# A change to a kernel

A Trainium2 kernel in Tile. Each change is traced through the code before it is run; then its result is given, and at the end why.

## The inputs

From the reference program:

~~~python
D_MODEL = 1024
BATCH = 1
SEQ = 256
DEPTH = 1
ATT_Q_HEADS = 8
ATT_KV_HEADS = 2
ATT_HEAD_DIM = 64
WINDOW = 128
ATT_BLOCK = 128
GLA_HEADS = 4
GLA_DK = 64
GLA_DV = 128
GLA_GATE_RANK = 16
GLA_GATE_NORMALIZER = 16.0
GLA_CHUNK = 64
N_EXPERTS = 32
TOP_K = 4
D_EXPERT = 1024
SWIGLU_LIMIT = 7.0
SWIGLU_ALPHA = 1.702
MOE_BLOCK = 128
NORM_EPS = 1e-6
ATT_WIDTH = ATT_Q_HEADS * ATT_HEAD_DIM
ATT_KV_WIDTH = ATT_KV_HEADS * ATT_HEAD_DIM
GLA_K_WIDTH = GLA_HEADS * GLA_DK
GLA_V_WIDTH = GLA_HEADS * GLA_DV
MIX_WIDTH = ATT_WIDTH + GLA_V_WIDTH
IN_SPLITS = (ATT_WIDTH, ATT_KV_WIDTH, ATT_KV_WIDTH, GLA_K_WIDTH, GLA_K_WIDTH, GLA_V_WIDTH, GLA_V_WIDTH, GLA_GATE_RANK)
IN_WIDTH = 2 * ATT_WIDTH + 2 * ATT_KV_WIDTH + 2 * GLA_K_WIDTH + 2 * GLA_V_WIDTH + GLA_GATE_RANK - ATT_WIDTH
D_FF = 2816
A_HEADS = 8
A_HEAD_DIM = 64
A_WIDTH = A_HEADS * A_HEAD_DIM
MOBA_BLOCK = 256
MOBA_TOPK = 3
Q_CHUNK = 64
G_GROUPS = 8
G_CHUNK = 128
G_WIDTH = 512
G_GROUP_DIM = G_WIDTH // G_GROUPS
def setup_inputs(seed=0):
    out = dict(first_inputs(seed))
    for name, value in second_inputs(seed + 1).items():
        if name != "x":
            out[name + "_2"] = value
    return out
def setup_inputs(seed=0):
    import zlib
    import numpy as np
    out = dict(_drawn_inputs(seed))
    spreads = {}
    factors = {'g_post_mix': 4.626,
     'g_post_ffn': 8.0,
     'g_gla_norm': 2.715,
     'sinks': 4.359,
     'b_router': 3.606,
     'b_mlp1': 7.807,
     'b_mlp2': 8.0,
     'ffn1_norm_2': 2.792,
     'mix_norm_2': 2.812,
     'gmlp_ln_g_2': 8.0,
     'gmlp_ln_b_2': 45.82,
     'gmlp_b_s_2': 3.798,
     'b_gate_2': 8.0,
     'ffn2_norm_2': 3.149}
    for name, (base, spread) in spreads.items():
        noise = np.random.default_rng([zlib.crc32(name.encode()), seed]).standard_normal(out[name].shape)
        drawn = base * np.exp(spread * noise) if base else spread * noise
        out[name] = __import__('jax').numpy.asarray(drawn.astype(out[name].dtype))
    for name, factor in factors.items():
        out[name] = (out[name] * factor).astype(out[name].dtype)
    return out
~~~

## The kernel

This version passes the check below. Parts that the changes do not touch are left out, as marked.

~~~python
from contextlib import ExitStack
import numpy as np
import concourse.bass as bass
import concourse.tile as tile
from concourse import mybir
from concourse.bass import ds
from concourse._compat import with_exitstack
F32 = mybir.dt.float32
F32R = mybir.dt.float32r
BF16 = mybir.dt.bfloat16
I32 = mybir.dt.int32
U32 = mybir.dt.uint32
AF = mybir.ActivationFunctionType
OP = mybir.AluOpType
AX = mybir.AxisListType
ET = mybir.EngineType
T = 256
D = 1024
KD = D // 128
NE = 32
# ... lines 21 to 27 left out
NA = 4
# ... lines 29 to 36 left out
def body(ctx: ExitStack, tc: tile.TileContext, I, out, dbg=None, n_experts=NE):
# ... lines 38 to 42 left out
    const = ctx.enter_context(tc.tile_pool(name="const", bufs=1))
    xpool = ctx.enter_context(tc.tile_pool(name="xres", bufs=1))
    ring = ctx.enter_context(tc.tile_pool(name="ring", bufs=1))
    rst = ctx.enter_context(ExitStack())
    mconst = rst.enter_context(tc.tile_pool(name="mconst", bufs=1))
    b13 = mconst.tile([128, 2 * D], BF16, name="b13")
    oh3 = mconst.tile([128, NE], BF16, name="oh3")
    b2 = mconst.tile([128, D // 4], F32, name="b2")
    S1 = ctx.enter_context(ExitStack())
    h1 = S1.enter_context(tc.tile_pool(name="h1", bufs=1))
    Y = S1.enter_context(tc.tile_pool(name="proj", bufs=1))
    S2 = ctx.enter_context(ExitStack())
    E = S2.enter_context(tc.tile_pool(name="early", bufs=1))
# ... lines 56 to 61 left out
    def acc(name):
        return psA.tile([128, 512], F32, name=name, tag="acc")
    def wps(name):
        if len(banks) == 1:
            return banks["w"].tile([128, 512], F32, name=name, tag="w")
        tags = banks["tags"]
        tags.append(tags.pop(0))
        return banks["w"].tile([128, 512], F32, name=name, tag=tags[-1], bufs=1)
    chunks = []
    state = {"loaded": 0}
    slots = [(ring, f"chunk{i}", 10 ** 9) for i in range(NA)]
# ... lines 73 to 75 left out
    tiles = {}
    where = {}
    def add(key, *parts):
        where[key] = len(chunks)
        chunks.append(parts)
    def load_more():
        while state["loaded"] < len(chunks) and slots:
            i = state["loaded"]
            s = slots.pop(0)
            if i >= s[2]:
                continue
            t = s[0].tile([128, 2048], F32, name="chunk", tag=s[1], bufs=1)
            tiles[i] = t
            slot_of[i] = s
            for view, src in chunks[i]:
                nc.sync.dma_start(view(t), src)
            state["loaded"] += 1
            for _ in range(small_at.get(i, 0)):
                if small:
                    nc.sync.dma_start(*small.pop(0))
# ... lines 96 to 100 left out
    def more_slots(stack, name, n, limit, side="left"):
# ... lines 102 to 126 left out
        for _ in range(n):
# ... lines 128 to 160 left out
    x_tok = xpool.tile([128, 2, D], F32, name="x_tok", tag="xa")
# ... lines 162 to 169 left out
    row = {}
    r = 0
    for name, n in names:
        row[name] = r
# ... lines 174 to 178 left out
        small.append((t, bass.AP(tensor=src.tensor, offset=src.offset, ap=[[0, 128], [1, n]])))
# ... lines 180 to 197 left out
    ident = const.tile([128, 128], F32, name="ident")
# ... lines 199 to 205 left out
    nc.gpsimd.affine_select(ident, ones, pat, OP.is_equal, 0.0, base=0, channel_multiplier=-1)
    nc.gpsimd.affine_select(upper, ones, pat, OP.is_ge, 0.0, base=0, channel_multiplier=-1)
# ... lines 208 to 234 left out
    def iota(name, n, base, mult=0):
# ... lines 236 to 244 left out
    def transpose(dst, src):
        nc.tensor.transpose(dst, src, ident)
    def split(pool, src, shape, name, tag, bufs, hi_view=None):
        hi = pool.tile(shape, F32R, name=name + "h", tag=tag + "h", bufs=bufs)
        lo = pool.tile(shape, F32R, name=name + "l", tag=tag + "l", bufs=bufs)
        nc.scalar.activation(hi, src, AF.Copy)
        nc.vector.tensor_tensor(lo, src, hi.bitcast(F32), op=OP.subtract)
        return hi, lo
    def mm3(ps, wl, xl, nk, first=True, k0=0):
# ... lines 254 to 264 left out
        for _ in range(3):
# ... lines 266 to 271 left out
    def sqrt_table():
        nc.scalar.activation(eps_t[:, 1:2], eps_t[:, 0:1], AF.Sqrt)
    def rsqrt_of(pool, ss, n, scale):
# ... lines 275 to 277 left out
        nc.scalar.activation(y, ss, AF.Sqrt, scale=scale, bias=eps_t[:, 0:1])
        nc.vector.tensor_scalar(v, ss, scale, EPS, op0=OP.mult, op1=OP.add)
# ... lines 280 to 282 left out
        nc.vector.scalar_tensor_tensor(y, a, 1.5, y, op0=OP.add, op1=OP.mult)
        return y
    ssum = const.tile([128, 2, 2, 2], F32, name="ssum")
    def token_rstd(pool, i):
# ... lines 287 to 294 stand in the diff
                self.p = self.ps("st")
            g = c % 4
            nc.tensor.matmul(self.p[32 * g:32 * g + 32, :T], avg[:, 0:32], square, start=(c < 4), stop=(c >= 4),
                             tile_position=(0, 32 * g), skip_group_check=True)
        def part_out(self):
            self.part = self.pool.tile([128, T], F32, name="part", tag="part", bufs=1)
            nc.vector.tensor_copy(self.part, self.p[:, :T])
        def tokens(self):
            pool = self.pool
            if self.part is None:
                self.part_out()
            q = self.ps("st2")
            for b in range(2):
                nc.tensor.matmul(q[:, b:b + 1], self.part[:, b * 128:(b + 1) * 128], over32[:, 0:1], start=(b == 0),
                                 stop=(b == 1), skip_group_check=True)
            v = pool.tile([128, 2], F32, name="var", tag="var", bufs=1)
            nc.vector.tensor_scalar(v, q[:, 0:2], EPS, None, op0=OP.add)
            self.y = rsqrt(pool, v, 2, "rsq")
            return self.y
        def rows(self):
            u = self.ps("st3")
            for b in range(2):
# ... lines 317 to 322 stand in the diff
            o = banks[c // 2][:, (c % 2) * 256:(c % 2) * 256 + 256]
            cs = slice(c * 128, (c + 1) * 128)
            f = first and c % 2 == 0
            for a, b in ((wh[:, cs], xh), (wh[:, cs], xl), (wl[:, cs], xh)):
                nc.tensor.matmul(o, a, b, start=f, stop=False, skip_group_check=True)
# ... lines 328 to 331 left out
    class Units:
        def __init__(self, pool, bufs, ahead, high=0):
            self.pool, self.bufs, self.ahead, self.high = pool, bufs, ahead, high
            self.items, self.got = [], {}
            self.highs = self.lows = 0
        def plan(self, key, view, last, spec=None):
            self.items.append((key, view, last, spec))
        def high_to(self, n):
            while self.highs < min(n, len(self.items)):
# ... lines 341 to 343 left out
                hi = self.pool.tile([128, 1024], F32R, name="uh", tag="uh", bufs=self.bufs)
# ... lines 345 to 347 left out
        def emit_to(self, n):
            while self.lows < min(n, len(self.items)):
                key, view, last, spec = self.items[self.lows]
                self.high_to(self.lows + 1)
                hi = self.got[self.lows]
                lo = self.pool.tile([128, 1024], F32R, name="ul", tag="ul", bufs=self.bufs)
                vh, vl = (hi, lo) if spec is None else (spec(hi), spec(lo))
                nc.vector.tensor_tensor(vl, view(raw(key)), vh.bitcast(F32), op=OP.subtract)
                self.got[self.lows] = (hi, lo)
                self.lows += 1
                if last:
                    done(key)
        def get(self, i):
            self.high_to(i + 1 + self.ahead + self.high)
            self.emit_to(i + 1 + self.ahead)
# ... lines 363 to 368 left out
    class Stats:
        def __init__(self, pool, ps):
            self.pool, self.ps = pool, ps
            self.sq = pool.tile([128, KD, T], F32, name="sq", tag="sq", bufs=1)
        def square(self, c, x):
            nc.scalar.activation(self.sq[:, c:c + 2, :], x, AF.Square)
        def add(self):
            self.r = Rstd(self.pool, self.ps)
            for c in range(KD):
                self.r.add(c, self.sq[:, c, :])
        def part_out(self):
            self.r.part_out()
        def tokens(self):
            return self.r.tokens()
# ... lines 383 to 403 stand in the diff
                st.square(c, self.x[:, c:c + 2, :])
    def later(g):
        yield
        yield from g
    class Pipe:
        def __init__(self):
            self.steps = []
        def start(self, g):
            if next(g, self) is not self:
                self.steps.append(g)
        def tick(self):
            self.steps = [g for g in self.steps if next(g, self) is not self]
# ... lines 416 to 418 left out
    class Attention:
        def __init__(self, pool, bank, qT, kT, v, mask, scale, sink, hi, lo):
            self.pool, self.bank, self.qT, self.kT, self.v, self.mask = pool, bank, qT, kT, v, mask
            self.scale, self.sink, self.hi, self.lo = scale, sink, hi, lo
        def step(self, i):
            pool, qT, kT = self.pool, self.qT, self.kT(i)
            ps = [self.bank("sc0"), self.bank("sc1")]
            for s in range(2):
                r = slice(64 * s, 64 * s + 64)
                nc.tensor.matmul(ps[s][:, 128:384], qT[r, i, 128:256], kT[r, :], start=True, stop=False,
                                 skip_group_check=True)
                nc.tensor.matmul(ps[s][:, 0:128], qT[r, i, 0:128], kT[r, 0:128], start=False, stop=False,
                                 skip_group_check=True)
                nc.tensor.matmul(ps[s][:, 0:384], ident_b, self.mask, start=False, stop=True, skip_group_check=True)
            yield
            S = pool.tile([128, 2, 384], F32, name="S", tag="S", bufs=2)
            st = pool.tile([128, 5, 2, 2], F32, name="attst", tag="attst", bufs=2)
            m, nm, l, es, rl = (st[:, q] for q in range(5))
            parts = [(h, b, sl) for h in range(2) for b, sl in ((0, slice(0, 128)), (1, slice(128, 384)))]
# ... lines 438 to 450 left out
            for h, b, sl in parts:
                nc.scalar.activation(S[:, h, sl], ps[h][:, sl], AF.Exp, bias=nm[:, b, h:h + 1],
                                     scale=0.125 if self.scale is None else self.scale[:, b:b + 1],
                                     accum_out=l[:, b, h:h + 1])
# ... lines 455 to 459 left out
            for h, b, sl in parts:
                nc.scalar.activation(S[:, h, sl], S[:, h, sl], AF.Copy, scale=rl[:, b, h:h + 1])
            yield
            PT = pool.tile([128, 2, 3, 128], F32, name="PT", tag="PT", bufs=1)
            for h in range(2):
                pt = wps("ptp")
                for s in range(3):
                    transpose(pt[:, s * 128:(s + 1) * 128], S[:, h, s * 128:(s + 1) * 128])
                nc.scalar.activation(PT[:, h], pt[:, :384].rearrange("p (s q) -> p s q", s=3), AF.Copy)
            yield
            po = self.bank("pvo")
            for b in range(2):
                for s in range(2):
                    o = po[64 * s:64 * s + 64, :]
                    v = self.v(i, s, b)
                    if b == 0:
                        nc.tensor.matmul(o[:, 0:256], v, PT[:, s, 0:2, :], start=True, stop=False, skip_group_check=True)
                    else:
                        nc.tensor.matmul(o[:, 128:256], v, PT[:, s, 2, :], start=False, stop=True,
                                         skip_group_check=True)
# ... lines 480 to 485 stand in the diff
    lbias = const.tile([128, NE], F32, name="lbias")
    xT = xpool.tile([128, KD, T], F32, name="xT", tag="xb")
    def whole(j):
        return lambda t: t.rearrange("p (k n) -> p k n", n=256)[:, :, j * 128:(j + 1) * 128]
# ... lines 490 to 493 left out
    with ExitStack() as ph:
        P = ph.enter_context(tc.tile_pool(name="pre", bufs=1, side="right"))
# ... lines 496 to 498 left out
        S0 = ph.enter_context(ExitStack())
        h1h = h1.tile([128, KD, T], F32R, name="h1h")
        h1l = h1.tile([128, KD, T], F32R, name="h1l")
        sq = E.tile([128, KD, T], F32, name="sq")
        p = acc("cp")
        nc.tensor.transpose(p[:, 0:32], cvec, ident[0:32, 0:32])
# ... lines 505 to 511 left out
        ps = [wps("xp") for _ in range(4)]
# ... lines 513 to 543 left out
        U = Units(Y, 3, 2)
# ... lines 545 to 553 left out
        st = Rstd(E, acc)
# ... lines 555 to 561 left out
        rs = st.rows()
        xn = sq
# ... lines 564 to 591 left out
        Z = S0.enter_context(tc.tile_pool(name="att", bufs=1, side="right"))
# ... lines 593 to 600 left out
        bps = wps
# ... lines 602 to 688 left out
        def gla_scale():
# ... lines 690 to 695 left out
            for n in range(len(work) + 2):
# ... lines 697 to 699 left out
                if 1 <= n <= len(work):
                    _, _, a, b = work[n - 1]
                    nc.scalar.activation(ts[n - 1], a if b is None else ts[n - 1], AF.Exp)
                if n < len(work):
                    _, _, a, b = work[n]
                    ts.append(Z.tile([128, 8, 64], F32, name="gexp", tag="gexp", bufs=2))
# ... lines 706 to 724 left out
        def gla_states():
            for n in range(3):
                pkv = bps("pkv")
                r = slice(64 * (n % 2), 64 * (n % 2) + 64)
                for j in range(2):
                    nc.tensor.matmul(pkv[:, j * 256:(j + 1) * 256], kdt[r, n // 2, j, :],
                                     gv[r, n // 2, j * 256:(j + 1) * 256], start=(j == 0), stop=False,
                                     skip_group_check=True)
# ... lines 733 to 743 left out
        def gla_out():
            for b in range(2):
# ... lines 746 to 758 left out
                scr = Z.tile([128, 4, 128], F32, name="scr", tag="gexp", bufs=2)
                nc.scalar.activation(scr, po.rearrange("p (h v) -> p h v", h=4), AF.Square, scale=128.0 ** -0.5)
                nc.vector.tensor_reduce(ss[:, b * 4:b * 4 + 4], scr, axis=AX.X, op=OP.add)
# ... lines 762 to 769 left out
        def gla_end(h):
            pt = bps("ot")
# ... lines 772 to 774 left out
            of = Z.tile([128, T], F32, name="of", tag="of", bufs=4)
            nc.vector.scalar_tensor_tensor(of, pt[:, :T], 0.5, sgT[:, h, :], op0=OP.mult, op1=OP.mult)
            nc.scalar.activation(mixh[:, 4 + h, :], of, AF.Copy)
            yield
            nc.vector.tensor_tensor(mixl[:, 4 + h, :], of, mixh[:, 4 + h, :].bitcast(F32), op=OP.subtract)
        gs1 = P.tile([128, D], F32, name="gs1")
# ... lines 781 to 793 stand in the diff
            nc.vector.tensor_tensor(w_rt, w_rt, gs[:, 2, :][:, :, None].to_broadcast([128, KD, NE]), op=OP.mult)
            yield
        def both(*steps):
            for g in steps:
                yield from g
# ... lines 799 to 847 left out
        Y = S3.enter_context(tc.tile_pool(name="wout", bufs=1, side="right"))
        more_slots(rst, "ringb", NB, state["moe_end"])
        U = Units(Y, 3, 1)
# ... lines 851 to 853 left out
        parts = ((0, 0), (1, 0), (0, 1), (1, 1))
        y_ps = [acc("y") for _ in parts]
        def out_k(k, w, n):
            b, h = parts[n]
            t, cs = slice(b * 128, (b + 1) * 128), slice(h * 512, (h + 1) * 512)
            for i, (x, v) in enumerate(((mixh, w[0]), (mixl, w[0]), (mixh, w[1]))):
                nc.tensor.matmul(y_ps[n], x[:, k, t], v[:, cs], start=(k + i == 0), stop=(k + i == 9),
                                 skip_group_check=True)
# ... lines 862 to 877 left out
        def squares(i, x, n):
            b, h = parts[n]
            sq = P.tile([128, 512], F32, name="sq1", tag="ms", bufs=1)
            nc.scalar.activation(sq, x, AF.Square, accum_out=ssum[:, i, h, b:b + 1])
# ... lines 882 to 891 left out
        for n, (b, h) in enumerate(parts):
            xv = x_tok[:, b, h * 512:(h + 1) * 512]
# ... lines 894 to 896 left out
    def vcol(name):
        return lambda c: vT[:, row[name] + c:row[name] + c + 1]
    order = {}
    seq1, seq2 = [], []
    def plan_block():
        def reg(name):
            order[name] = len(U.items)
        def plan_ffn(n, seq):
# ... lines 905 to 909 left out
            for kind, f in seq:
                p, a = divmod(f, 2)
                if kind == "gu":
                    for s in ("g", "u"):
                        reg((s, n, f))
                        U.plan((s, n, p), whole(a), a == 1, k128)
                else:
                    reg(("d", n, f))
                    U.plan(("d", n, p), (lambda a: lambda t: t[:, a * 1024:(a + 1) * 1024])(a), a == 1)
        plan_ffn(1, seq1)
        for s, js in (("in2", IN2), ("gate", range(8))):
            for j in js:
                for a in range(2):
                    reg((s, j, a))
                    U.plan((s, j), whole(a), a == 1, k128)
        for j in range(2):
            for a in range(2):
                for s in ("ba", "bg"):
                    reg((s, j, a))
                    U.plan((s, j), (lambda a: lambda t: t.rearrange("p (k n) -> p k n", n=512)[:, :, a * 256:(a + 1) * 256])(a),
                           a == 1, lambda t: t.rearrange("p (k n) -> p k n", n=256))
        for j in range(4):
            for a in range(2):
# ... lines 933 to 942 stand in the diff
            s = F.tile([128, T], F32, name="fs", tag="fs", bufs=2)
            for a0, a1 in halves:
                p = gups[f][a0][:, a0 * T:a1 * T].rearrange("p (a t) -> p a t", t=T)
                nc.vector.tensor_tensor(gu[:, a0:a1, :], p,
                                        rs[:, None, :].to_broadcast([128, a1 - a0, T]), op=OP.mult)
                if a0 == 0:
                    nc.scalar.activation(s, gu[:, 0, :], AF.Sigmoid)
                    nc.vector.tensor_tensor(s, gu[:, 0, :], s, op=OP.mult)
                if a1 == 1:
                    yield
            nc.vector.tensor_tensor(s, gu[:, 1, :], s, op=OP.mult)
            sp[f] = split(F, s, [128, T], "sp", "sp", n + 1)
            yield
        for kind, f in seq:
            if kind == "gu":
                last = f == NF - 1
                gups[f] = [wps("gu")] * 2
# ... lines 960 to 966 stand in the diff
                if f == 1:
                    rs = st.rows_sb()
                    next(act(0))
                g = act(f, ((0, 1), (1, 2)) if last else ((0, 2),))
                if last:
# ... lines 972 to 992 stand in the diff
                cs = slice(2 * b, 2 * b + 2)
                nc.vector.scalar_tensor_tensor(x_out[:, cs, :], dps[b].rearrange("p (a t) -> p a t", a=2), 0.5,
                                               x[:, cs, :], op0=OP.mult, op1=OP.add)
                out.high(2 * b, 2 * b + 2)
            if b:
                out.low(2 * b - 2, 2 * b)
        return out
    with ExitStack() as ph:
        P = ph.enter_context(tc.tile_pool(name="moe", bufs=1, side="right"))
        more_slots(rst, "ringd", ND, state["moe_end"])
        hth = P.tile([128, 2, D], F32R, name="hth")
        htl = P.tile([128, 2, D], F32R, name="htl")
        q1 = P.tile([128, 2, NE], F32, name="q1")
        gt2 = P.tile([128, 2, NE, 2], F32, name="gt2")
        for b in range(2):
            nc.gpsimd.tensor_copy(gt2[:, b, :, 0], tokid[:, b:b + 1].to_broadcast([128, NE]))
# ... lines 1009 to 1015 left out
        def gather_rows(sel, w):
            ps = []
            for q in range(2):
                p = wps("xrp")
                f = True
                for b in range(2):
                    for h in (hth, htl):
                        nc.tensor.matmul(p[0:w, :], sel[:, b], h[:, b, q * 512:(q + 1) * 512], start=f, stop=False,
                                         skip_group_check=True)
# ... lines 1025 to 1027 left out
        def gather_half(ps, q, w, xg, tag="xr"):
# ... lines 1029 to 1033 left out
            for c in range(4 * q, 4 * q + 2):
                nc.scalar.activation(xg[:, c, 0:w], p[:, (c - 4 * q) * w:(c - 4 * q + 1) * w], AF.Identity,
                                     scale=gs[:, 2, c:c + 1], bias=modT[:, 24 + c:25 + c])
# ... lines 1037 to 1041 left out
        def gather(sel, w, xg, tags=("xr", "xr")):
# ... lines 1043 to 1052 left out
            return P.tile([128, KD, group_size(gi) * CAP], F32, name="xg", tag="xg", bufs=2)
        strict = P.tile([128, 128], BF16, name="strict")
        nc.gpsimd.affine_select(strict, ones, pat, OP.is_gt, 0.0, base=0, channel_multiplier=-1)
        ones_b = P.tile([128, 128], BF16, name="ones_b")
        nc.gpsimd.memset(ones_b, 1.0)
        x1 = xpool.tile([128, KD, T], F32, name="x1", tag="xb")
        pts = [acc("ht") for _ in range(4)]
        pl = wps("pl")
        for h in range(2):
            for b in range(2):
                for c in range(4 * h, 4 * h + 4):
                    transpose(pts[c // 2][:, (c % 2) * 256 + b * 128:(c % 2) * 256 + b * 128 + 128],
                              x_tok[:, b, c * 128:(c + 1) * 128])
            nc.scalar.activation(x1[:, 4 * h:4 * h + 2, :], pts[2 * h].rearrange("p (a t) -> p a t", a=2), AF.Copy)
            nc.vector.tensor_copy(x1[:, 4 * h + 2:4 * h + 4, :], pts[2 * h + 1].rearrange("p (a t) -> p a t", a=2))
            if h == 0:
                yt = token_rstd(P, 1)
        for c in range(KD):
            g = c % 4
            nc.tensor.matmul(pl[32 * g:32 * g + 32, :T], w_rt[:, c, :], x1[:, c, :], start=(c < 4), stop=(c >= 4),
                             tile_position=(0, 32 * g), skip_group_check=True)
        lpart = P.tile([128, T], F32, name="lpart", tag="og")
        nc.scalar.activation(lpart, pl[:, :T], AF.Copy)
        pl = wps("pl2")
        for b in range(2):
# ... lines 1078 to 1083 stand in the diff
                                           op0=OP.mult, op1=OP.add)
        dump("logits", rt)
        for b, h in parts:
            hs = slice(h * 512, (h + 1) * 512)
            nc.scalar.activation(hth[:, b, hs], x_tok[:, b, hs], AF.Copy, scale=yt[:, b:b + 1])
        def low(n):
            b, h = parts[n]
            hs = slice(h * 512, (h + 1) * 512)
            nc.vector.scalar_tensor_tensor(htl[:, b, hs], x_tok[:, b, hs], yt[:, b:b + 1], hth[:, b, hs].bitcast(F32),
                                           op0=OP.mult, op1=OP.subtract)
# ... lines 1094 to 1103 left out
        for b in range(2):
            nc.vector.tensor_tensor(oh[:, b], iota_e[:, None, :].to_broadcast([128, 4, NE]),
                                    if8[:, b, 0:4][:, :, None].to_broadcast([128, 4, NE]), op=OP.is_equal)
# ... lines 1107 to 1109 left out
        pp = wps("pp")
        nc.tensor.matmul(pp[:, 0:32], strict, M[:, 0, :], start=True, stop=False, skip_group_check=True)
        nc.tensor.matmul(pp[:, 32:64], ones_b, M[:, 0, :], start=False, stop=False, skip_group_check=True)
        nc.tensor.matmul(pp[:, 32:64], strict, M[:, 1, :], start=False, stop=False, skip_group_check=True)
        nc.tensor.matmul(pp[:, 64:96], ones_b, M[:, 0, :], start=False, stop=False, skip_group_check=True)
        nc.tensor.matmul(pp[:, 64:96], ones_b, M[:, 1, :], start=False, stop=True, skip_group_check=True)
        low(0)
        low(1)
# ... lines 1118 to 1120 left out
        nc.vector.tensor_scalar(nit, pp[:, 64:96], float(MORE - 1 - CAP), None, op0=OP.add)
        nc.vector.tensor_scalar(nit, nit, MORE.bit_length() - 1, None, op0=OP.arith_shift_right)
        nc.vector.tensor_scalar(nit, nit, 0.0, None, op0=OP.max)
        low(2)
        low(3)
# ... lines 1126 to 1133 stand in the diff
        nc.scalar.activation(ex, ex, AF.Exp)
        og = P.tile([128, 2, 4, NE], F32, name="og", tag="og")
        nc.vector.tensor_reduce(es[:, 0, :], ex, axis=AX.X, op=OP.add)
        nc.vector.reciprocal(es[:, 1, :], es[:, 0, :])
        nc.vector.tensor_tensor(ex, ex, es[:, 1, :][:, :, None].to_broadcast([128, 2, 4]), op=OP.mult)
        for b in range(2):
            nc.vector.tensor_tensor(og[:, b], oh[:, b], ex[:, b, :][:, :, None].to_broadcast([128, 4, NE]), op=OP.mult)
            nc.vector.tensor_reduce(gt2[:, b, :, 1], og[:, b].rearrange("p k e -> p e k"), axis=AX.X, op=OP.add)
        gd = P.tile([128, 2, 4, NE], F32, name="gd")
        gT = P.tile([128, T], F32, name="gT")
        nc.vector.tensor_copy(gd, gt2[:, :, None, :, 1].to_broadcast([128, 2, 4, NE]))
        SW.close()
        MW = ph.enter_context(ExitStack())
# ... lines 1147 to 1154 stand in the diff
                for c in range(128 // w):
                    nc.tensor.matmul(pm[w * c:w * c + w, 0:2], sel[:, b, :].bitcast(F32), gt2[:, b, e, :],
                                     start=(b == 0), stop=(b == 1), skip_group_check=True, tile_position=(0, w * c))
            nc.vector.tensor_copy(tg, pm[:, 0:2])
            nc.vector.tensor_scalar(sg, iota_t, pm[:, 0:1], None, op0=OP.is_equal)
# ... lines 1160 to 1162 left out
        def up_start(us, w, e):
            for u, i, c in blocks(us, w):
                nc.tensor.matmul(u, oh3[:, e:e + 1].to_broadcast([128, w]), b13[:, i * 512:(i + 1) * 512], start=True,
                                 stop=False, skip_group_check=True, tile_position=(0, c))
        def glu(us, a_sb, rs=(0,)):
            for r in rs:
# ... lines 1169 to 1178 left out
        def turn(a_sb, rs, aT, pt):
            for r in rs:
                for h in range(2):
                    transpose(pt[:, (2 * r + h) * 128:(2 * r + h + 1) * 128], a_sb[:, r, h * 128:(h + 1) * 128])
                nc.scalar.activation(aT[:, r * 256:(r + 1) * 256], pt[:, r * 256:(r + 1) * 256], AF.Copy)
        def down_q(yp, w, wt, q, aT, part=None):
            n = 128 // w
            m = D // n
            r, c = divmod(q, n)
            for h in range(2):
                a = aT[:, (2 * r + h) * 128 + c * w:(2 * r + h) * 128 + (c + 1) * w]
                for d in range(n):
                    o = h * D + d * m
                    if part is not None:
# ... lines 1193 to 1195 left out
                    nc.tensor.matmul(yp[w * d:w * d + w, 0:m], a, wt[:, o:o + m],
                                     start=(q + h == 0), stop=(q + h == 4), skip_group_check=True,
                                     tile_position=(0, w * d))
        def rows_out(yp, w, tg):
            m = w * D // 128
            yh = P.tile([128, m], F32R, name="yh", tag="yh", bufs=1)
            yl = P.tile([128, m], F32R, name="yl", tag="yl", bufs=1)
            nc.scalar.activation(yh, yp[:, 0:m], AF.Copy, scale=tg[:, 1:2])
# ... lines 1204 to 1215 stand in the diff
        ax = P.tile([128, 1, 256], F32, name="ax")
        xgx = P.tile([128, KD, MORE], F32, name="xgx", tag="og")
        vx = P.tile([128, 512], F32, name="vx")
        def next_slots(e, done):
# ... lines 1220 to 1223 left out
        def further(e):
# ... lines 1225 to 1234 left out
            us = [wps("v")]
            up_start(us, MORE, e)
            for k in range(KD):
                for u, i, c in blocks(us, MORE):
                    nc.tensor.matmul(u, xgx[:, k, :], load(("m1", e, k), i), start=False, stop=(k == KD - 1),
                                     skip_group_check=True, tile_position=(0, c))
# ... lines 1241 to 1250 left out
        for e in range(n_experts):
            gi, j = divmod(e, GB)
            look = j == 0 and gi + 1 < ng
            sel, xg = cur
# ... lines 1255 to 1257 left out
            def up(i, ks, us=us, xg=xg, e=e, j=j):
                for k in ks:
                    for u, n, c in blocks(us, CAP)[2 * i:2 * i + 2]:
                        nc.tensor.matmul(u, xg[:, k, j * CAP:(j + 1) * CAP], raw(("m1", e, k))[:, n * 512:(n + 1) * 512],
                                         start=False, stop=(k == KD - 1), skip_group_check=True, tile_position=(0, c))
# ... lines 1263 to 1266 left out
            if late is not None:
# ... lines 1268 to 1271 left out
                nxg = group_tile(gi + 1)
                ahead = nsel, nxg
                gather_half(xrs, 0, w, nxg)
            up(0, (3,))
# ... lines 1276 to 1281 stand in the diff
                if 0 in ks:
                    up_start(vs, MORE, e)
                for k in ks:
                    for u, n, c in blocks(vs, MORE):
                        nc.tensor.matmul(u, xgx[:, k, :], raw(("m1", e, k))[:, n * 512:(n + 1) * 512], start=(k == 4),
                                         stop=(k % 4 == 3), skip_group_check=True, tile_position=(0, c))
                return vs[0]
            with tc.If(more > 0):
                next_slots(e, CAP)
                nc.scalar.activation(vx, up_more(range(4)), AF.Copy)
# ... lines 1292 to 1296 left out
            up(1, range(5, KD))
            if late is None:
                pt = wps("gtp")
                for b in range(2):
# ... lines 1301 to 1310 stand in the diff
            tg = P.tile([128, 2], F32, name="tg", tag="tg", bufs=1)
            sg = P.tile([128, T], F32R, name="sg", tag="sg", bufs=1)
            glu(us, a_sb)
            with tc.If(more > 0):
                nc.vector.tensor_tensor(vx, vx, up_more(range(4, KD)), op=OP.add)
# ... lines 1316 to 1318 left out
            slots_of(e, sel[:, :, j], CAP, tg, sg)
            pt = wps("apt")
            turn(a_sb, (0,), aT, pt)
            glu(us, a_sb, (1,))
            yp = wps("yp")
# ... lines 1324 to 1328 left out
            with tc.If(more > 0):
                aTx = P.tile([128, 256], F32, name="aTx", tag="s", bufs=1)
                turn(ax, (0,), aTx, wps("apt"))
                yx = wps("yp")
# ... lines 1333 to 1341 left out
            late = rows_out(yp, CAP, tg), CAP, sg
# ... lines 1343 to 1345 left out
        del banks["tags"]
        banks["w"] = ctx.enter_context(tc.tile_pool(name="psV", bufs=4, space=bass.MemoryType.PSUM))
        rst.close()
        B = ctx.enter_context(tc.tile_pool(name="blk2", bufs=1))
# ... lines 1350 to 1381 stand in the diff
        Q = mx.enter_context(tc.tile_pool(name="mix2", bufs=1, side="right"))
        ath = Q.tile([128, 4, T], F32R, name="ath")
        atl = Q.tile([128, 4, T], F32R, name="atl")
        gmh = Q.tile([128, 4, T], F32R, name="gmh")
# ... lines 1386 to 1389 left out
        m2 = mx.enter_context(ExitStack())
        W = m2.enter_context(tc.tile_pool(name="mix2a", bufs=1, side="right"))
# ... lines 1392 to 1394 left out
        m3 = m2.enter_context(ExitStack())
        W3 = m3.enter_context(tc.tile_pool(name="mix2b", bufs=1, side="right"))
# ... lines 1397 to 1405 left out
        def turned(src, dst, scale=None):
# ... lines 1407 to 1478 left out
        st = Stats(B, acc)
        rs = None
        held = []
        for n, j in enumerate(IN2):
            ps = wps("z2")
            for a in range(2):
# ... lines 1485 to 1494 left out
                elif 2 * n + a == 2:
                    rs = st.rows_sb()
# ... lines 1497 to 1537 left out
        W = mx.enter_context(tc.tile_pool(name="mix2d", bufs=1, side="right"))
        mgh = W.tile([128, KD, T], F32R, name="mgh")
        mgl = W.tile([128, KD, T], F32R, name="mgl")
        def merged(c, ps):
# ... lines 1542 to 1545 left out
            nc.scalar.activation(mgh[:, c, :], g[:, 0, :], AF.Copy)
            yield
            nc.vector.tensor_tensor(mgl[:, c, :], g[:, 0, :], mgh[:, c, :].bitcast(F32), op=OP.subtract)
        for j in range(2):
            for a in range(2):
                ua, ug = (U.get(order[(s, j, a)]) for s in ("ba", "bg"))
                for o in range(2):
                    ps = wps("br")
                    mm3(ps[:, 0:T], pair(ua, 256, o * 128), (ath, atl), 4)
                    mm3(ps[:, T:2 * T], pair(ug, 256, o * 128), (gmh, gml), 4, first=False)
# ... lines 1556 to 1562 stand in the diff
                c = 2 * j + a
                ps = wps("o2")
                mm3(ps[:, :T], pair(U.get(order[("out2", j, a)])), (mgh, mgl), KD)
                nc.vector.scalar_tensor_tensor(x4[:, c, :], ps[:, :T], 0.5, x3[:, c, :], op0=OP.mult, op1=OP.add)
                xn.high(c, c + 1)
                if c:
# ... lines 1569 to 1575 stand in the diff
        b, h = parts[n]
        return b, h, slice(h * 512, (h + 1) * 512)
    def turn_x4(f):
        if f == 0:
            t = B.tile([128, D], F32, name="fgain", tag="sq", bufs=1)
            g = I["final_norm_2"]
            nc.gpsimd.dma_start(t, bass.AP(tensor=g.tensor, offset=g.offset, ap=[[0, 128], [1, D]]))
            fg.append(t)
        elif f < 5:
            b, h, cs = part(f - 1)
            pt = wps("x4t")
            for c in range(4):
                transpose(pt[:, c * 128:(c + 1) * 128], x4[:, 4 * h + c, b * 128:(b + 1) * 128])
            nc.scalar.activation(x5[:, b, cs], pt, AF.Copy)
        elif f == NF - 1:
            sqrt_table()
    def down_part(n, f, w, sp):
        b, h, cs = part(n)
        t = slice(b * 128, (b + 1) * 128)
        for i, (v, u) in enumerate(((sp[0], w[0]), (sp[1], w[0]), (sp[0], w[1]))):
            nc.tensor.matmul(dps[n], v[:, t], u[:, cs], start=(f + i == 0), stop=(f + i == NF + 1),
                             skip_group_check=True)
# ... lines 1598 to 1606 left out
    F = ctx.enter_context(tc.tile_pool(name="ffn2", bufs=1, side="right"))
    swiglu(F, 2, xn, seq2, down2, turn_x4)
    o_tok = F.tile([128, 2, D], F32, name="o_tok")
    def sums(n):
        b, h, cs = part(n)
        xv = x5[:, b, cs]
        nc.vector.scalar_tensor_tensor(xv, dps[n], 0.5, xv, op0=OP.mult, op1=OP.add)
        sq = F.tile([128, 512], F32, name="sq5", tag="sq5", bufs=2)
        nc.scalar.activation(sq, xv, AF.Square, accum_out=ssum[:, 0, h, b:b + 1])
    def gained(n):
        b, _, cs = part(n)
# ... lines 1618 to 1622 left out
    def scaled(n, r):
        b, h, cs = part(n)
# ... lines 1625 to 1665 left out
~~~

## The check

Each version is built for the chip and then run in the instruction-level simulator with its race detector on. The run must end, and the outputs must be finite and agree with the reference within bounds. A version can fail by a data race, a semaphore race, a deadlock, NaN or inf, wrong values, a read of memory that it has not written, or a refusal by the build. The simulator fills memory that was never written with NaN and refuses most reads of bytes that still belong to an earlier tile. Tile gives a tile its slot at its first write; tiles of one tag take their slots in the order in which the code first writes them, while other ready work may be reordered; a deadlock over slots is found when the kernel is built. The race detector takes semaphore waits and drains, with what follows from them, as order. Queue order serves between TensorE's matmuls and transposes, except in the row-tile case below; on another engine it does not order a compute instruction's write after an earlier compute instruction's read, whatever the distance. It also counts as data races, when nothing orders them, two engines on one PSUM bank and 32-partition quadrant, reads included; two matmuls from different row tiles of one tiling mode into one bank and quadrant; and two Pool instructions in which different Q7 cores both read or both write the same 16 partitions, the cores being counted from each operand's start partition. A wait on an engine's compute instruction covers its earlier compute instructions. Most reads of SBUF or PSUM bytes last written under another tensor's name are refused, padding included.

## Change 1, to the kernel above

~~~diff
--- before.py
+++ after.py
@@ -287,8 +287,8 @@
         nc.vector.tensor_tensor(ssum[:, i, 0, :], ssum[:, i, 0, :], ssum[:, i, 1, :], op=OP.add)
         return rsqrt_of(pool, ssum[:, i, 0, :], 2, 1.0 / D)
     class Rstd:
-        def __init__(self, pool, ps):
-            self.pool, self.ps = pool, ps
+        def __init__(self, pool, ps, y=None):
+            self.pool, self.ps, self.y = pool, ps, y
             self.p = self.part = None
         def add(self, c, square):
             if self.p is None:
@@ -317,6 +317,10 @@
                 nc.tensor.matmul(u[:, b * 128:(b + 1) * 128], self.y[:, b:b + 1].to_broadcast([128, 128]), ident,
                                  start=(b == 0), stop=(b == 1), skip_group_check=True)
             return u[:, :T]
+        def rows_sb(self):
+            rs = self.pool.tile([128, T], F32, name="rs", tag="rs", bufs=1)
+            nc.scalar.activation(rs, self.rows(), AF.Copy)
+            return rs
     def down3(banks, w, xh, xl, first):
         wh, wl = w
         for c in range(KD):
@@ -383,21 +387,20 @@
         def rows(self):
             return self.r.rows()
         def rows_sb(self):
-            rs = self.pool.tile([128, T], F32, name="rs", tag="rs", bufs=1)
-            nc.scalar.activation(rs, self.r.rows(), AF.Copy)
-            return rs
+            return self.r.rows_sb()
     class Normed:
         def __init__(self, pool, x, gain):
             self.x, self.gain = x, gain
             self.hi = pool.tile([128, KD, T], F32R, name="nhi", tag="nhi", bufs=1)
             self.lo = pool.tile([128, KD, T], F32R, name="nlo", tag="nlo", bufs=1)
             self.pair = (self.hi, self.lo)
-        def high(self, c0, c1):
+        def high(self, c0, c1, x=None):
             for c in range(c0, c1):
-                nc.scalar.activation(self.hi[:, c, :], self.x[:, c, :], AF.Copy, scale=self.gain(c))
-        def low(self, c0, c1):
+                nc.scalar.activation(self.hi[:, c, :], self.x[:, c, :] if x is None else x, AF.Copy,
+                                     scale=self.gain(c))
+        def low(self, c0, c1, x=None):
             for c in range(c0, c1):
-                nc.vector.scalar_tensor_tensor(self.lo[:, c, :], self.x[:, c, :], self.gain(c),
+                nc.vector.scalar_tensor_tensor(self.lo[:, c, :], self.x[:, c, :] if x is None else x, self.gain(c),
                                                self.hi[:, c, :].bitcast(F32), op0=OP.mult, op1=OP.subtract)
         def squares(self, st):
             for c in range(0, KD, 2):
@@ -480,6 +483,14 @@
             yield
             nc.scalar.activation(self.hi[:, i, :], po[:, :T], AF.Copy)
             nc.vector.tensor_tensor(self.lo[:, i, :], po[:, :T], self.hi[:, i, :].bitcast(F32), op=OP.subtract)
+    def gain_row(dst, i):
+        for q in range(2):
+            p = wps("gp")
+            for c in range(4):
+                nc.tensor.matmul(p[:, c * 128:(c + 1) * 128], gs[:, i, 4 * q + c:4 * q + c + 1].to_broadcast([128, 128]),
+                                 ident, start=(c == 0), stop=(c == 3), skip_group_check=True)
+            yield
+            nc.scalar.activation(dst[:, q * 512:(q + 1) * 512], p, AF.Copy)
     modT = const.tile([128, 48], F32, name="modT")
     vT = const.tile([128, 128], F32, name="vT")
     gs = const.tile([128, 4, 8], F32, name="gs")
@@ -781,13 +792,7 @@
         def gain_rows():
             nc.vector.tensor_tensor(gs[:, 1, :], modT[:, 16:24], vT[:, 8:16], op=OP.mult)
             yield
-            for q in range(2):
-                p = bps("g1p")
-                for c in range(4):
-                    nc.tensor.matmul(p[:, c * 128:(c + 1) * 128], gs[:, 1, 4 * q + c:4 * q + c + 1].to_broadcast([128, 128]),
-                                     ident, start=(c == 0), stop=(c == 3), skip_group_check=True)
-                yield
-                nc.scalar.activation(gs1[:, q * 512:(q + 1) * 512], p, AF.Copy)
+            yield from gain_row(gs1, 1)
         def gains():
             nc.vector.scalar_tensor_tensor(gs[:, 2, :], modT[:, 32:40], 1.0, vT[:, 16:24], op0=OP.add, op1=OP.mult)
             nc.vector.tensor_tensor(gs[:, 3, :], modT[:, 40:48], vT[:, 24:32], op=OP.mult)
@@ -933,10 +938,10 @@
                 reg(("out2", j, a))
                 U.plan(("out2", j), whole(a), a == 1, k128)
         plan_ffn(2, seq2)
-    def swiglu(F, n, xn, seq, down, each=None):
+    def swiglu(F, n, xn, seq, down, each=None, y=None):
         sp = {}
         gups = {}
-        st = Stats(B, acc)
+        st = Stats(B, acc) if y is None else Rstd(B, acc, y)
         rs = None
         def act(f, halves=((0, 2),)):
             gu = F.tile([128, 2, T], F32, name="gu", tag="gu", bufs=2)
@@ -960,7 +965,7 @@
                 if last:
                     gups[f] = gups[f][0], wps("gu")
                 mm3(gups[f][0][:, 0:T], pair(U.get(order[("g", n, f)])), xn.pair, KD)
-                if f == 0:
+                if f == 0 and y is None:
                     xn.squares(st)
                     st.add()
                     st.part_out()
@@ -972,21 +977,22 @@
                     next(g)
                 mm3(gups[f][1][:, T:2 * T], pair(U.get(order[("u", n, f)])), xn.pair, KD, first=last)
                 if f == 0:
-                    st.tokens()
+                    if y is None:
+                        st.tokens()
                 else:
                     next(g)
                 if each is not None:
                     each(f)
             else:
                 down(f, sp.pop(f))
-    def ffn1(x, xn, x_out, gain):
+    def ffn1(x, xn, x_out, gain, y):
         dps = []
         def down(f, sp):
             if not dps:
                 dps.extend(acc("dn") for _ in range(4))
             down3(dps, U.get(order[("d", 1, f)]), *sp, f == 0)
         with tc.tile_pool(name="ffn1", bufs=1, side="right") as F:
-            swiglu(F, 1, xn, seq1, down)
+            swiglu(F, 1, xn, seq1, down, y=y)
         out = Normed(B, x_out, gain)
         for b in range(5):
             if b < 4:
@@ -1078,6 +1084,7 @@
             nc.tensor.matmul(pl[:, b * 32:(b + 1) * 32], lpart[:, b * 128:(b + 1) * 128], fold, start=(b == 0),
                              stop=(b == 1), skip_group_check=True)
         dump("x1T", x1)
+        slots.append((xpool, "xb", state["moe_end"]))
         rt = P.tile([128, 2, NE], F32, name="rt", tag="rt")
         for b in range(2):
             nc.vector.scalar_tensor_tensor(rt[:, b, :], pl[:, b * 32:(b + 1) * 32], yt[:, b:b + 1], lbias,
@@ -1126,8 +1133,6 @@
         xg0 = group_tile(0)
         gather(sel0, group_size(0) * CAP, xg0, ("xr", "yh"))
         cur = sel0, xg0
-        slots.append((xpool, "xa", state["moe_end"]))
-        load_more()
         ex = P.tile([128, 2, 4], F32, name="ex")
         es = P.tile([128, 2, 2], F32, name="esum")
         nc.vector.tensor_tensor(ex, v8[:, :, 0:4], v8[:, :, 0:1].to_broadcast([128, 2, 4]), op=OP.subtract)
@@ -1147,8 +1152,10 @@
         banks["w"] = MW.enter_context(tc.tile_pool(name="psM", bufs=1, space=bass.MemoryType.PSUM))
         banks["tags"] = ["w0", "w1"]
         o_ps = [acc("moe_o") for _ in range(4)]
-        def o_view(c):
-            return o_ps[c // 2][:, (c % 2) * 256:(c % 2) * 256 + 256]
+        def o_part(b, dh, n):
+            m = D // n
+            h, c = divmod(dh * m, 512)
+            return o_ps[2 * b + h][:, c:c + m]
         def slots_of(e, sel, w, tg, sg):
             pm = wps("pm")
             for b in range(2):
@@ -1204,12 +1211,14 @@
             nc.vector.scalar_tensor_tensor(yl, yp[:, 0:m], tg[:, 1:2], yh.bitcast(F32), op0=OP.mult, op1=OP.subtract)
             return yh, yl
         def spread(rows, w, sg):
-            for dd in range(w // 16):
-                for dh in range(128 // w):
-                    p = slice(w * dh, w * dh + w)
-                    for y in rows:
-                        nc.tensor.matmul(o_view(dh * (w // 16) + dd), y[p, dd * 128:(dd + 1) * 128], sg[p, :],
-                                         start=False, stop=False, skip_group_check=True, tile_position=(w * dh, 0))
+            n = 128 // w
+            for g in range(n // 2):
+                for y in rows:
+                    for b in range(2):
+                        for dh in (g, g + n // 2):
+                            p = slice(w * dh, w * dh + w)
+                            nc.tensor.matmul(o_part(b, dh, n), sg[p, b * 128:(b + 1) * 128], y[p, :], start=False,
+                                             stop=False, skip_group_check=True, tile_position=(w * dh, 0))
         NX = (T - CAP) // MORE
         tgx = P.tile([128, 2], F32, name="tgx")
         sgx = P.tile([128, T], F32R, name="sgx", tag="oh")
@@ -1276,6 +1285,10 @@
             up(1, (3,))
             if look:
                 gather_half(xrs, 1, w, nxg)
+            if e == n_experts - 1:
+                gs3 = P.tile([128, D], F32, name="gs3", tag="xg", bufs=2)
+                for _ in gain_row(gs3, 3):
+                    pass
             more = nc.values_load(nit[0:1, e:e + 1], min_val=0, max_val=NX)
             def up_more(ks, e=e):
                 vs = [wps("v")]
@@ -1301,10 +1314,10 @@
                     transpose(pt[:, b * 128:(b + 1) * 128], gd[:, b].rearrange("p g e -> p (g e)"))
                 nc.scalar.activation(gT, pt[:, :T], AF.Copy)
                 dump("gT", gT[0:32, :])
-                for c in range(2):
-                    for g in range(4):
+                for b in range(2):
+                    for g in (0, 2, 1, 3):
                         r = slice(32 * g, 32 * g + 32)
-                        nc.tensor.matmul(o_view(2 * g + c), b2[r, c * 128:(c + 1) * 128], gT[r, :], start=(c == 0),
+                        nc.tensor.matmul(o_part(b, g, 4), gT[r, b * 128:(b + 1) * 128], b2[r, :], start=(g % 2 == 0),
                                          stop=False, skip_group_check=True, tile_position=(32 * g, 0))
             a_sb = P.tile([128, 2, 256], F32, name="a_sb", tag="a_sb", bufs=1)
             aT = P.tile([128, 512], F32, name="aT", tag="aT", bufs=1)
@@ -1350,32 +1363,46 @@
         U = Units(B, 5, AHEAD, 1)
         plan_block()
         U.emit_to(1)
+        sqrt_table()
         spread(*late)
-        st = Stats(B, wps)
+        E = ph.enter_context(tc.tile_pool(name="moe_end", bufs=1, side="right"))
+        u = E.tile([128, 2, D], F32, name="og2")
+        scr = B.tile([128, KD, T], F32, name="sq", tag="sq", bufs=1)
+        def squares(i, x, b, h):
+            nc.scalar.activation(scr[:, 0:2, :], x.rearrange("p (a t) -> p a t", a=2), AF.Square,
+                                 accum_out=ssum[:, i, h, b:b + 1])
+        parts = ((0, 0), (0, 1), (1, 0), (1, 1))
+        for b, h in parts:
+            cs = slice(h * 512, (h + 1) * 512)
+            squares(0, o_ps[2 * b + h], b, h)
+            nc.vector.tensor_tensor(u[:, b, cs], o_ps[2 * b + h], gs3[:, cs], op=OP.mult)
+        r = token_rstd(E, 0)
+        x2 = xpool.tile([128, KD, T], F32, name="x2", tag="xb")
+        xn = Normed(B, x2, vcol("ffn1_norm_2"))
+        pts = []
+        for h in range(2):
+            for b in range(2):
+                xv = x_tok[:, b, h * 512:(h + 1) * 512]
+                nc.vector.scalar_tensor_tensor(xv, u[:, b, h * 512:(h + 1) * 512], r[:, b:b + 1], xv, op0=OP.mult,
+                                               op1=OP.add)
+            for c in range(4 * h, 4 * h + 4):
+                if c % 2 == 0:
+                    pts.append(acc("x2t"))
+                p = pts[c // 2][:, (c % 2) * 256:(c % 2) * 256 + 256]
+                for b in range(2):
+                    transpose(p[:, b * 128:(b + 1) * 128], x_tok[:, b, c * 128:(c + 1) * 128])
+            for c in range(4 * h, 4 * h + 4):
+                p = pts[c // 2][:, (c % 2) * 256:(c % 2) * 256 + 256]
+                xn.high(c, c + 1, p)
+                xn.low(c, c + 1, p)
+        for b, h in parts:
+            squares(1, x_tok[:, b, h * 512:(h + 1) * 512], b, h)
+        r2 = token_rstd(B, 1)
         for q in range(4):
-            st.square(2 * q, o_ps[q].rearrange("p (a t) -> p a t", a=2))
-        st.add()
-        E = ph.enter_context(tc.tile_pool(name="moe_end", bufs=1, side="right"))
-        og = E.tile([128, KD, T], F32, name="og2")
-        st.part_out()
-        for c in range(KD):
-            nc.scalar.activation(og[:, c, :], o_view(c), AF.Copy, scale=gs[:, 3, c:c + 1])
-        st.tokens()
-        U.emit_to(2)
-        rs = st.rows()
-        x2 = xpool.tile([128, KD, T], F32, name="x2", tag="xa")
-        xn = Normed(B, x2, vcol("ffn1_norm_2"))
-        for c in range(0, KD + 2, 2):
-            if c < KD:
-                cs = slice(c, c + 2)
-                nc.vector.tensor_tensor(x2[:, cs, :], og[:, cs, :], rs[:, None, :].to_broadcast([128, 2, T]), op=OP.mult)
-                nc.vector.tensor_tensor(x2[:, cs, :], x2[:, cs, :], x1[:, cs, :], op=OP.add)
-                xn.high(c, c + 2)
-            if c:
-                xn.low(c - 2, c)
+            nc.scalar.activation(x2[:, 2 * q:2 * q + 2, :], pts[q].rearrange("p (a t) -> p a t", a=2), AF.Copy)
         dump("x2T", x2)
-    x3 = xpool.tile([128, KD, T], F32, name="x3", tag="xb")
-    xn = ffn1(x2, xn, x3, vcol("mix_norm_2"))
+    x3 = xpool.tile([128, KD, T], F32, name="x3", tag="xa")
+    xn = ffn1(x2, xn, x3, vcol("mix_norm_2"), r2)
     dump("x3T", x3)
     pipe = Pipe()
     with ExitStack() as mx:
@@ -1556,7 +1583,7 @@
                     pipe.tick()
                     pipe.start(merged(j * 4 + a * 2 + o, ps))
         pipe.drain()
-        x4 = xpool.tile([128, KD, T], F32, name="x4", tag="xa")
+        x4 = xpool.tile([128, KD, T], F32, name="x4", tag="xb")
         xn = Normed(B, x4, vcol("ffn2_norm_2"))
         for j in range(4):
             for a in range(2):
@@ -1569,7 +1596,7 @@
                     xn.low(c - 1, c)
         xn.low(KD - 1, KD)
         dump("x4T", x4)
-    x5 = xpool.tile([128, 2, D], F32, name="x5", tag="xb")
+    x5 = xpool.tile([128, 2, D], F32, name="x5", tag="xa")
     parts = ((0, 0), (0, 1), (1, 0), (1, 1))
     dps, fg, held = [], [], []
     def part(n):
~~~

### Trace

1. Hunks in order.
 - `Rstd` takes `y` and gains `rows_sb` (tag `rs`); `Stats.rows_sb` delegates to it.
 - `Normed.high`/`low` take an optional `x`.
 - `gain_row(dst, i)` replaces the body of `gain_rows`, through `wps("gp")`.
 - `swiglu`/`ffn1` take `y` and skip the squares when it is given.
 - `slots.append((xpool, "xb", ...))` comes after `dump("x1T", x1)`; the `xa` append and its `load_more()` go.
 - `o_view(c)` becomes `o_part(b, dh, n)`, so the four `moe_o` banks hold tokens on partitions.
 - `spread` swaps stationary and moving operands and loops `g`, `y`, `b`, `dh`.
 - `gs3` is built at the last expert in tag `xg`.
 - The bias loop over `b2` is reordered and writes `o_part(b, g, 4)`.
 - The end of the phase is rewritten with `squares`, `u`, `token_rstd`, residual into `x_tok`, transposes, `xn`, `x2`.
 - `x2` and `x4` move to `xb`, `x3` and `x5` to `xa`.

2. `Rstd` with a given `y`. In `ffn1`, `st = Rstd(B, acc, y)` and the first use is `rs = st.rows_sb()` at f == 1. `rows()` needs only `self.y`, which is `r2 = token_rstd(B, 1)`, written before. `self.p` and `self.part` stay None and nobody reads them, because `st.tokens()` is skipped. The destination is [128, 256] F32, the size `Stats.rows_sb` used. Closed.

3. `Normed` with `x`. `high` passes `p`, a 256-column PSUM slice, to an ACTIVATE with F32R output; `low` reads the same slice on VectorE as its only PSUM tensor input. `gain(c)` is a pointer scalar in `vT`. Both are legal, and two engines on that bank are serialized by Tile's bank tracking.

4. `gain_row(gs3, 3)` at e = 31. Four matmuls fill 512 columns of one bank, start at c = 0 and stop at c = 3, then a copy writes half of `gs3`. q = 0 and q = 1 fill all 1024 columns. Can a `wps` tag still be live? The printed tags are `w0` and `w1`; the two `gp` tiles are used up one after the other, and two rotations leave the order unchanged. At e = 31 `look` is false as `gi + 1 < ng` fails, so no `nxg` competes for `xg`; the older of its two slots belongs to a group already finished. `gs[:, 3, :]` is written by `gains`. Closed as far as the printed lines go.

5. Slots. `x1` (tag `xb`) is read by the `pl` matmuls and `dump`, both before the append, so a chunk written there waits for finished readers. `x_tok` in `xa` is now read until the end of the MoE phase, and the removed append is what would have taken its slot. `x2` in `xb` is written after the chunks limited by `state["moe_end"]`. `x3` in `xa` follows the last read of `x_tok` (transposes and `squares(1, ...)`). `x4` in `xb` follows `x2`, whose last reader is the residual of `ffn1`; `x5` in `xa` follows `x3`, last read when `x4` is made. No cycle shows. The lines in `load_more`'s callers left out could shift timing.

6. Values of `o_part`. With n = 4, m = 256: dh = 0 gives (h 0, c 0), dh = 1 gives (0, 256), dh = 2 gives (1, 0), dh = 3 gives (1, 256). With n = 2, m = 512: dh = 0 gives h 0, dh = 1 gives h 1. `yp` puts output block d at partitions w*d, so y[p, :] is column block dh. The indexing agrees. `b2` is [128, 256], with row group 32*g beside block g. Its operands are both F32, those of `spread` both F32R.

7. Which widths occur? `blocks(us, CAP)[2 * i:2 * i + 2]` with i in 0, 1 means four blocks of 512 in two banks, so CAP is 64. `us = [wps("v")]` for MORE puts four blocks in one bank, so MORE is 32. `spread` with w = 64: n = 2, one g, dh in (0, 1). Row tile 0 writes `o_ps[2b]`, row tile 64 writes `o_ps[2b+1]`. Do two row tiles of this mode share a bank? Over b = 0, 1 and both y: banks 0 and 2 from row tile 0, banks 1 and 3 from row tile 64. They never share, so this case is clean.

8. The bias loop, run at the first expert because `late is None`. b = 0, g in (0, 2, 1, 3), each with `tile_position=(32 * g, 0)` and K = 32:
 - g = 0: row tile 0, `o_ps[0]` columns 0 to 255, start.
 - g = 2: row tile 64, `o_ps[1]` columns 0 to 255, start.
 - g = 1: row tile 32, `o_ps[0]` columns 256 to 511, no start.
 - g = 3: row tile 96, `o_ps[1]` columns 256 to 511.
 The output has 128 partitions, since `gT[r, b * 128:(b + 1) * 128]` is 128 columns wide, so each write covers all four quadrants. Row tiles 0 and 32 therefore write one bank and the same quadrants, in one tiling mode, with one matmul between them. b = 1 repeats it on `o_ps[2]` and `o_ps[3]`.

9. Does something order g = 0 before g = 1? Both are TensorE instructions, with only the g = 2 matmul issued between them; no other engine produces an operand between them, `gT` and `b2` being ready for both. The Trainium skill's PSUM page says different row tiles may not access one bank at the same time and that software must synchronise them; on chip this raised PSUM_COLLISION or gave silently wrong sums. Queue order is all that stands between them, and the check excludes it across row tiles. Does the g = 2 matmul in between help? It is itself another row tile, and distance is no wait. Disjoint columns do not help either, as the clash is by bank and quadrant. The removed form, `o_view(2 * g + c)` = `o_ps[g]`, gave every row tile its own bank. The reorder to (0, 2, 1, 3) keeps only neighbours apart.

10. The same in `spread` with w = 32: g = 0 uses row tiles 0 and 64, g = 1 uses 32 and 96. The last g = 0 write into `o_ps[2]` (b = 1, dh = 0) is followed by dh = 2, then the g = 1 writes, including dh = 1 into `o_ps[2]`. No wait separates them. This runs only when `more > 0`.

11. The end of the phase. `squares(0, ...)` on ScalarE and the multiply on VectorE read one bank and are serialized by Tile. `scr` reuses tag `sq` in B with its old shape. `pts` takes four `acc` slots once `o_ps` has been read. `u` is as large as the old `og2`. Start bits: g = 0 clears bank 2b before g = 1 writes cleared columns, so in-order values would be right.

12. Weighing. The arithmetic, slots and space hold in the printed lines. The bias loop puts row tiles 0 and 32, and 64 and 96, into shared banks unconditionally at the first expert, with no semaphore between; the conditional `spread` adds the same later. The forecast is a data race report of the PSUM row-tile kind, met first in the bias matmuls.

Verdict before the run: it fails with a data race (chance of passing: 17 in 100).

### Result

The version failed with a data race.

~~~text
PsumBankConflict: PSUM bank conflict (core 0): PE WRITE(moe_o_1908) and the earlier PE WRITE(moe_o_1908) both use PSUM bank 1, partitions 0-31, and nothing orders them: the earlier instruction is PE instruction #937 and engine PE is only synchronized with PE instructions through #936. PSUM collision: two Tensor Engine matmuls from different row tiles (stationary operands at SBUF partitions 0 and 32, tiling mode 32x128) write the same PSUM bank quadrant (partitions 0-127 and 0-127) without ordering. The PE array runs different row tiles of one tiling mode concurrently; on trn2 this is NRT error 1004 (PSUM_COLLISION) at 4 or more fp32 columns per matmul and silently wrong sums at 1-2 columns.
Prior Instruction I-2085 :  PE Matmult wait:S[Activation_49]>=167 out=[dt.float32@moe_o_1908_set:[[512, 128], [1, 256]]] in=[dt.float32@b2_69_set:[[256, 32], [1, 256]], dt.float32@gT_1902_set:[[256, 32], [1, 128]]] start_tensor_calc=True stop_tensor_calc=False tile_size=(32, 128) tile_position=(0, 0) 
Current Instruction I-2087 :  PE Matmult out=[dt.float32@moe_o_1908_set+256:[[512, 128], [1, 256]]] in=[dt.float32@b2_69_set+8192:[[256, 32], [1, 256]], dt.float32@gT_1902_set+8192:[[256, 32], [1, 128]]] start_tensor_calc=False stop_tensor_calc=False tile_size=(32, 128) tile_position=(32, 0) 
~~~

## Trying a fix

Steps 8 and 9 found it: prior I-2085 is g = 0 at row tile 0, current I-2087 is g = 1 at row tile 32, in columns 0 and 256 of one `moe_o` bank. Step 10's `spread` at width 32 likely repeats it, so both are mended.

~~~diff
--- before.py
+++ after.py
@@ -1206,20 +1206,28 @@
         def rows_out(yp, w, tg):
             m = w * D // 128
-            yh = P.tile([128, m], F32R, name="yh", tag="yh", bufs=1)
-            yl = P.tile([128, m], F32R, name="yl", tag="yl", bufs=1)
-            nc.scalar.activation(yh, yp[:, 0:m], AF.Copy, scale=tg[:, 1:2])
-            nc.vector.scalar_tensor_tensor(yl, yp[:, 0:m], tg[:, 1:2], yh.bitcast(F32), op0=OP.mult, op1=OP.subtract)
+            yh = P.tile([128, 512], F32R, name="yh", tag="yh", bufs=1)
+            yl = P.tile([128, 512], F32R, name="yl", tag="yl", bufs=1)
+            gate = tg[:, 1:2]
+            if m < 512:
+                gate = tgw[:, 4:6]
+                nc.vector.tensor_scalar(gate, tgw[:, 2:4], tg[:, 1:2], None, op0=OP.mult)
+            for a in range(512 // m):
+                cs = slice(a * m, (a + 1) * m)
+                nc.scalar.activation(yh[:, cs], yp[:, 0:m], AF.Copy, scale=gate[:, a:a + 1])
+                nc.vector.scalar_tensor_tensor(yl[:, cs], yp[:, 0:m], gate[:, a:a + 1], yh[:, cs].bitcast(F32),
+                                               op0=OP.mult, op1=OP.subtract)
             return yh, yl
         def spread(rows, w, sg):
-            n = 128 // w
-            for g in range(n // 2):
-                for y in rows:
-                    for b in range(2):
-                        for dh in (g, g + n // 2):
-                            p = slice(w * dh, w * dh + w)
-                            nc.tensor.matmul(o_part(b, dh, n), sg[p, b * 128:(b + 1) * 128], y[p, :], start=False,
-                                             stop=False, skip_group_check=True, tile_position=(w * dh, 0))
+            for y in rows:
+                for b in range(2):
+                    for dh in range(2):
+                        p = slice(64 * dh, 64 * dh + 64)
+                        nc.tensor.matmul(o_part(b, dh, 2), sg[p, b * 128:(b + 1) * 128], y[p, :], start=False,
+                                         stop=False, skip_group_check=True, tile_position=(64 * dh, 0))
         NX = (T - CAP) // MORE
-        tgx = P.tile([128, 2], F32, name="tgx")
+        tgw = P.tile([128, 6], F32, name="tgw")
+        tgx = tgw[:, 0:2]
+        nc.vector.tensor_reduce(tgw[:, 2:6], ident.rearrange("p (g c) -> p g c", g=4), axis=AX.X, op=OP.add)
+        nc.vector.tensor_tensor(tgw[:, 2:4], tgw[:, 2:4], tgw[:, 4:6], op=OP.add)
         sgx = P.tile([128, T], F32R, name="sgx", tag="oh")
         ax = P.tile([128, 1, 256], F32, name="ax")
@@ -1313,11 +1321,14 @@
                 for b in range(2):
                     transpose(pt[:, b * 128:(b + 1) * 128], gd[:, b].rearrange("p g e -> p (g e)"))
-                nc.scalar.activation(gT, pt[:, :T], AF.Copy)
+                go = gd.rearrange("p b g e -> p (b g e)")
+                nc.scalar.activation(gT, pt[:, :T], AF.Copy, scale=tgw[:, 2:3])
+                nc.scalar.activation(go, pt[:, :T], AF.Copy, scale=tgw[:, 3:4])
                 dump("gT", gT[0:32, :])
                 for b in range(2):
-                    for g in (0, 2, 1, 3):
-                        r = slice(32 * g, 32 * g + 32)
-                        nc.tensor.matmul(o_part(b, g, 4), gT[r, b * 128:(b + 1) * 128], b2[r, :], start=(g % 2 == 0),
-                                         stop=False, skip_group_check=True, tile_position=(32 * g, 0))
+                    for h in range(2):
+                        r = slice(64 * h, 64 * h + 64)
+                        for a, gt in enumerate((gT, go)):
+                            nc.tensor.matmul(o_part(b, 2 * h + a, 4), gt[r, b * 128:(b + 1) * 128], b2[r, :],
+                                             start=(a == 0), stop=False, skip_group_check=True, tile_position=(64 * h, 0))
             a_sb = P.tile([128, 2, 256], F32, name="a_sb", tag="a_sb", bufs=1)
             aT = P.tile([128, 512], F32, name="aT", tag="aT", bufs=1)
~~~

Each `moe_o` bank now takes writes from one 64-row tile only: 0 for h = 0, 64 for h = 1. Masks from `ident` zero the other 32-row group, so sums stay the same. `go` overlays `gd`, `yh` and `yl` keep their 512-column slots, and `tgw` is 24 bytes, inside the 32-byte padding. Risks are left-out users of `tgx` or `rows_out`, and a fault later in the rewritten ending. A pass is likelier. Chance of passing: 71 in 100.

The patched version passed the check.

The pass confirms bias sums and space. Whether the run took the `more > 0` branch is not shown, so the masked width-32 path is not proven by it; its callers are left out. The patch cures the fault without an added wait: in the printed writes each bank keeps one 64-row tile. It gives up the separate 32-row tiles there. The patched version was not run on a chip.

## Why change 1 failed

The deciding rule, in the check and in the Trainium skill's PSUM page, is that different row tiles of one mode may not write one bank and quadrant unordered. Tile adds nothing beyond queue order directly between two TensorE matmuls that write one tile. Before the change `spread` was protected like the bias loop: at w = 32, `o_view(dh * (w // 16) + dd)` kept row tile 32 * dh in bank `o_ps[dh]`.

The hazard is real on trn2: the matmuls are 256 columns wide, and the skill page measured error 1004 from 4 columns up. This kernel on a chip was not run.

The trace in hindsight. Step 8 decided it, and step 9 showed that only queue order stands between the two writes. Step 4 rests partly on left-out lines for the live `wps` tags, and step 5 for the slot callers; the patched version keeps both, so the pass settles them for the check. Step 10's second fault, `spread` at w = 32, was not reached by the failing run; the patched version removes it by widening the rows to 512 columns and using 64-row tiles. Step 7's w = 64 case holds: its matmuls keep their banks and row tiles in the patched version.

To carry over. When matmul operands are swapped so that accumulators change layout, list for each `tile_position` row the bank and quadrants its output now covers. Two row tiles of one mode in a shared bank and quadrant need real order between them (a semaphore wait or a drain), or must be given separate banks or quadrants, or become one row tile, as in the repair here, which zeroes the rows that do not belong; interleaving or disjoint columns do not order them.
